# A change to a kernel

A Trainium2 kernel in raw Bass. Each change is traced through the code before it is run; then its result is given, and at the end why.

## The inputs

From the reference program:

~~~python
D_MODEL = 1024
BATCH = 1
SEQ = 1024
DEPTH = 1
GLA_HEADS = 4
GLA_KEY_DIM = D_MODEL // 2
GLA_VALUE_DIM = D_MODEL
GLA_HEAD_K = GLA_KEY_DIM // GLA_HEADS
GLA_HEAD_V = GLA_VALUE_DIM // GLA_HEADS
GATE_RANK = 16
GATE_NORMALIZER = 16.0
CHUNK = 64
POOL_GROUPS = 4
POOL_WIDTH = D_MODEL // 2
POOL_GROUP_W = POOL_WIDTH // POOL_GROUPS
POOL_OUT_GROUP_W = D_MODEL // POOL_GROUPS
POOL_WINDOWS = (2, 4, 8, 16)
N_BRANCHES = 2
D_FF = -(-8 * D_MODEL // (3 * 256)) * 256
IN_WIDTH = 2 * GLA_KEY_DIM + 2 * GLA_VALUE_DIM + 2 * GATE_RANK + POOL_WIDTH + N_BRANCHES * D_MODEL
EPS = 1e-6
ML_HEADS = 4
ML_QK = 64
ML_V = 128
ML_CONV = 4
ML_CHUNK = 64
MLA_HEADS = 8
MLA_NOPE = 64
MLA_ROPE = 32
MLA_V = 64
MLA_Q_RANK = 256
MLA_KV_RANK = 128
ROPE_THETA = 10000.0
Q_BLOCK = 128
D_FF_2 = 4 * D_MODEL
ML_WIDTH = ML_HEADS * ML_V
MLA_WIDTH = MLA_HEADS * MLA_V
MIX_WIDTH = ML_WIDTH + MLA_WIDTH
QK_COLS = 2 * ML_HEADS * ML_QK
GATE_COLS = 2 * ML_HEADS
_drawn_inputs = setup_inputs
def setup_inputs(seed=0):
    out = dict(first_inputs(seed))
    for name, value in second_inputs(seed + 1).items():
        if name != "x":
            out[name + "_2"] = value
    return out
def setup_inputs(seed=0):
    import zlib
    import numpy as np
    out = dict(_drawn_inputs(seed))
    spreads = {}
    factors = {'b_decay_fwd': 3.6,
     'b_decay_bwd': 3.493,
     'conv_b_2': 23.009,
     'q_norm_2': 6.955,
     'kv_norm_2': 4.3,
     'ml_head_norm_2': 8.0}
    for name, (base, spread) in spreads.items():
        noise = np.random.default_rng([zlib.crc32(name.encode()), seed]).standard_normal(out[name].shape)
        drawn = base * np.exp(spread * noise) if base else spread * noise
        out[name] = jnp.asarray(drawn.astype(out[name].dtype))
    for name, factor in factors.items():
        out[name] = (out[name] * factor).astype(out[name].dtype)
    return out
~~~

## The kernel

This version passes the check below. Parts that the changes do not touch are left out, as marked.

~~~python
import itertools
from contextlib import ExitStack
import concourse.bass as bass
from concourse import mybir
ALU = mybir.AluOpType
ACT = mybir.ActivationFunctionType
AX = mybir.AxisListType
F32 = mybir.dt.float32
F32R = mybir.dt.float32r
I32 = mybir.dt.int32
BF16 = mybir.dt.bfloat16
P = 128
D = 1024
T = 1024
KT = D // P
HALF = 512
EPS = 1e-6
GH = 4
C = T // P
D_FF = 2816
D_FF2 = 4096
# ... lines 22 to 28 stand in the diff
for _name, _n in VEC_ROWS:
# ... lines 30 to 32 left out
F2 = D_FF2 // P
# ... lines 34 to 45 left out
NORM_AT = {}
# ... lines 47 to 49 left out
    NORM_AT[_name] = _i
# ... lines 51 to 84 left out
RING = 4
# ... lines 86 to 92 stand in the diff
P2O = P2 + 4 * CH2
N_PAIR = P2O + 4 * CH2
P1_LAST, P2_LAST = P2 - 1, N_PAIR - 1
SEQ = [(p, r) for p, rs in ((0, (0, 3, 4, 1)), (1, (0, 3, 4)), (0, (2,)), (1, (1, 2)), (0, (5, 6)), (1, (5, 6)))
       for r in rs]
SEQ += [(p, r) for p in range(2, N_PAIR) for r in (FIRST if p == P2 else ORDER)]
N_SEQ = len(SEQ)
# ... lines 100 to 106 left out
LAST = {1: P1O - 1, 2: P1O + 3, 3: P1O + 7, 4: P2O - 1, 5: P2O + 3, 6: P2O + 7, 7: P2O + 11}
# ... lines 108 to 115 left out
    for first, versions, at, free in ((0, (1, 2, 3), [order.index(r) for r in range(7)], 7),
                                      (P2, (4, 5, 6, 7), [5, 1, 2, 0, 4, 3, 6], 7)):
# ... lines 118 to 125 left out
def done(p, r):
    return AT[p, r] + 1
# ... lines 128 to 132 left out
def posted(p, what):
    return POST_AT[p, what] + 1
# ... lines 135 to 155 left out
SEMS = ("in_sum in_hi in_lo in_product in_first in_post t_fresh t_gained "
# ... lines 157 to 165 left out
        "vh_t s_ready pt_ready pv_ready gates_loaded norm_row mv_loaded "
# ... lines 167 to 180 stand in the diff
         "kt_turned": ("yb_scaled", 8), "kw_made": ("o_sum", 8), "u_made": ("lat_sum", 4),
# ... lines 182 to 200 left out
BEFORE2 = {"b_hi": 12, "b_lo": 12, "t_made": 17, "t_hi": 16, "t_lo": 16, "h_floor": 3 * N_HID1,
           "h_square": 4 * N_HID1, "h_mixed": 4 * N_HID1,
           "hid_stored": (32 * ((N_HID1 + 1) // 2), 32 * (N_HID1 // 2))}
def two_block_kernel(nc, A, out):
    ctx = ExitStack()
    def dram(name, shape):
        return nc.dram_tensor(name, shape, F32, kind="Internal").ap()
# ... lines 208 to 218 left out
    w_down = A["w_down_2"][0].rearrange("(k p) n -> p k n", p=P)
    proj = dram("proj", (N_PROJ * P, T))
    proj2 = dram("proj2", (N_IN2 * P, T))
    o_d = dram("gla_out", (D, T))
    x_d = dram("x_feature_major", (D, T))
    x2_d = dram("x_block2", (D, T))
    x3_d = dram("x_after_mixer2", (D, T))
# ... lines 226 to 232 stand in the diff
        def sb(name, shape, dt=F32, c=ctx):
            return c.enter_context(nc.sbuf_tensor(name, shape, dt))
        S = {n: ctx.enter_context(nc.semaphore(n)) for n in SEMS}
        for n in PAIRED:
            S[n] = [ctx.enter_context(nc.semaphore(f"{n}{i}")) for i in range(2)]
        for n, (earlier, _) in {**LATER, **LATER_PAIRED}.items():
# ... lines 239 to 241 left out
        def count(name, *v):
            if name in ("op_landed", "x1_back"):
                return S[name][v[0]], (OPERANDS if name == "op_landed" else X1_BACK)[v[0]][1] + v[1]
            if len(v) == 2:
                return S[name][v[0]], LATER_PAIRED[name][1][v[0]] + v[1]
            return S[name], LATER[name][1] + v[0]
        def count2(name, *v):
            if len(v) == 2:
                return count(name, v[0], BEFORE2[name][v[0]] + v[1])
            return count(name, BEFORE2[name] + v[0])
        S["x_loaded"] = [ctx.enter_context(nc.semaphore(f"x_loaded{i}")) for i in range(C)]
        S["out_stored"], S["r_bc_loaded"] = S["x_loaded"][:4], S["x_loaded"][4:]
        PS = [ctx.enter_context(nc.psum_tensor(f"ps{i}", [P, T], F32)) for i in range(4)]
        acc = sb("acc", [P, KT, T])
# ... lines 256 to 261 left out
        ident = sb("ident", [P, P])
        ones = sb("ones", [P, P])
# ... lines 264 to 266 left out
        small = sb("small", [P, 64])
# ... lines 268 to 274 stand in the diff
            return bytok[:, i * C:(i + 1) * C].rearrange("p (c o) -> p c o", o=1)
        def by_tile(t):
            return t.rearrange("p (c t) -> p c t", c=C)
# ... lines 278 to 311 left out
        def at(name, shape, kb, dt=F32):
            return nc.alloc_sbuf_tensor_at(name, shape, dt, offset=LEFT + int(kb * KB))
        LEFT = 16512
        R0 = 75.5
# ... lines 316 to 329 left out
        wsums_ = {q: [at(f"sw_sum{q}_{i}", [P, 4 * P], kb) for i, kb in enumerate(kbs)] for q, kbs in sums_at.items()}
        first_, u2a, u2b, u3_ = [at(f"s_{n}", [P, HALF], kb) for n, kb in
                                 (("p0", R0 + 128), ("u2", R0 + 130), ("u2_of_1", R0 + 118), ("u3", 70))]
# ... lines 333 to 350 stand in the diff
        gq, gk, gv, gr = acc[:, 0, :], acc[:, 1, :], acc[:, 2:4, :], acc[:, 6:8, :]
# ... lines 352 to 354 left out
        def load_unit(sp, u, src, nk=KT, parts=None):
            if u.c >= 2:
                sp.wait_ge(S["w_split"], u.times(1, -1))
            dst = raw[:, u.par, 0:nk * P].rearrange("p (k c) -> p k c", k=nk)
            for (a, b, s_) in parts or [(0, P, src)]:
                sp.dma_start(dst[:, :, a:b], s_).then_inc(S["w_landed"][u.par], 16)
# ... lines 361 to 363 left out
        def load_head(sp, h, i, parts):
# ... lines 365 to 367 left out
            dst = raw[:, u.par, s].rearrange("p (k c) -> p k c", k=nk)
# ... lines 369 to 434 left out
        def norm_add(dve, name, k, src=None):
# ... lines 436 to 442 left out
                dve.tensor_copy(ssq[:, :], sq).then_inc(S["sq_added"], 1)
            else:
                dve.wait_ge(S["sq_added"], m)
                dve.tensor_tensor(ssq[:, :], ssq[:, :], sq, ALU.add).then_inc(S["sq_added"], 1)
# ... lines 447 to 460 left out
        def norm_sum(pe, name, nk, ps=2):
# ... lines 462 to 466 left out
        def norm_mean(dve, name, nk, ps=2):
# ... lines 468 to 475 left out
        def norm_root(act, name, dst, ps=2):
# ... lines 477 to 494 left out
        def store_dve(dve, u, first, before, pair=None):
# ... lines 496 to 641 left out
            dve.tensor_scalar(tok(0), tok(0), 1.0 / D, EPS, ALU.mult, ALU.add).then_inc(S["norm_mean"], 1)
# ... lines 643 to 1053 left out
            dve.tensor_scalar(mn[:, :], decay_bank(h, d)[:, :], col("b_decay_bwd" if d else "b_decay_fwd", h), 0.0,
                              ALU.add, ALU.min).then_inc(S["z_min"], 1)
# ... lines 1056 to 1419 left out
                    dve.tensor_tensor(t, t, gr[:, e, :], ALU.mult).then_inc(S["o_gate"], 1)
# ... lines 1421 to 1583 left out
        H1, H2 = slice(0, HALF), slice(HALF, T)
# ... lines 1585 to 1653 left out
                dve.tensor_copy(ssq[:, :], stage[:, 1, :]).then_inc(S["sq_added"], 1)
            else:
                dve.tensor_tensor(ssq[:, :], ssq[:, :], stage[:, 1, :], ALU.add).then_inc(S["sq_added"], 1)
# ... lines 1657 to 1831 left out
                dve.tensor_tensor(hidden(i, 0), bank(p, 4), rstd2[:, H1], ALU.mult).then_inc(S["s_post"], 1)
# ... lines 1833 to 1846 left out
                dve.tensor_tensor(hidden(i, 0), bank(p, 4), hidden(i, 0), ALU.mult).then_inc(S["s_post"], 1)
# ... lines 1848 to 1861 left out
            dve.tensor_scalar(tok(0), SUMS1[:, :, 0:1], 1.0 / D, EPS, ALU.mult, ALU.add).then_inc(S["norm_mean"], 1)
# ... lines 1863 to 1962 left out
                dve.tensor_copy(ssqA[:, :], sqa[:, :]).then_inc(S["sq_added"], 1)
            else:
                dve.wait_ge(S["sq_added"], m)
                dve.tensor_tensor(ssqA[:, :], ssqA[:, :], sqa[:, :], ALU.add).then_inc(S["sq_added"], 1)
# ... lines 1967 to 2029 left out
            dve.tensor_tensor(tok(1), tok(1), tok(0), ALU.mult).then_inc(S["norm_mean"], 1)
# ... lines 2031 to 2192 left out
        RP = slice(64, 128)
# ... lines 2194 to 2278 left out
            dve.tensor_tensor_scan(grow, on4, lf, 0.0, ALU.mult, ALU.add).then_inc(S["g_step"], 1)
            dve.wait_ge(S["g_step"], 1)
            dve.tensor_tensor(arow, ig, grow, ALU.subtract).then_inc(S["g_step"], 1)
            dve.tensor_tensor(rrow[0], grow, mrow, ALU.subtract).then_inc(S["g_step"], 1)
# ... lines 2283 to 2292 left out
            dve.tensor_scalar(cq[:, t, :], cb[:, t, 3:3 + T], col("conv_w_2", 12 + t), col("conv_b_2", t),
                              ALU.mult, ALU.add).then_inc(S["conv_step"], 1)
# ... lines 2295 to 2299 left out
        ROT, VTH = x4[:, 0, :], x4[:, 3, :]
        QK_SCALE = 96.0 ** -0.5
        qT = acc
        NQ = [(2 * a + s, i) for a in range(4) for i in range(C) for s in range(2)]
# ... lines 2304 to 2899 left out
        HT = (slice(0, HALF), slice(HALF, T))
# ... lines 2901 to 2974 left out
        def x3_turn(pe, t, n):
# ... lines 2976 to 2979 left out
            for c in range(4):
                a = t * HALF + c * P
                tr = pe.transpose(PS[3][:, m % 2 * HALF + c * P:m % 2 * HALF + (c + 1) * P],
# ... lines 2983 to 3094 left out
                dve.tensor_tensor(x, x, xrh[t][:, k, :], ALU.add).then_inc(S["x_added"], 1)
# ... lines 3096 to 3148 left out
        def pairs():
# ... lines 3150 to 3154 left out
            for c in range(len(HALF1)):
                for n1, n2 in OUT1:
                    out.append((w_f1o, (n1 * P, n2 * P), 8 * c, HALF1[c]))
            for c in range(CH2):
                for t in range(4):
# ... lines 3160 to 3166 stand in the diff
            return PAIRS[p][3]
        def hi_of(p, r):
            return (ophi if kh(p) == 4 else ophi3)[slot(p, r)]
        def lo_of(p, r):
            return (oplo if kh(p) == 4 else oplo3)[slot(p, r)]
        def fresh_of(p, r):
            return (fresh if kh(p) == 4 else fresh3)[slot(p, r)]
        def bank(p, r):
            b = BANK[r]
            return PS[2 * (p % 2) + b // 2][:, b % 2 * HALF:(b % 2 + 1) * HALF]
# ... lines 3177 to 3186 left out
        def pair_weights(sp, p):
            w, cols_, k0, n = PAIRS[p]
            if p == P2 + 2:
                sp.wait_ge(*count("s_product", done(P2, FIRST[-1])))
            elif p >= 2 and p not in (P2, P2 + 1):
# ... lines 3192 to 3197 stand in the diff
        def weight_block(p, r):
            t, n = raw_of(p), kh(p)
# ... lines 3200 to 3205 left out
        def weight_sums(pool, p, which):
# ... lines 3207 to 3209 left out
            if which == 1:
# ... lines 3211 to 3213 left out
                if p in (2, P2 + 1):
                    pool.wait_ge(S["rstd_ready"], NORM_AT["ffn" if p == 2 else "mlp"] + 1)
# ... lines 3216 to 3336 left out
        def product(pe, m):
# ... lines 3338 to 3350 left out
            for k in range(n):
                wh, wl = wshi[ring(m)][:, k * P:(k + 1) * P], wslo[ring(m)][:, k * P:(k + 1) * P]
                for i, (w, x) in enumerate(((wh, hi), (wh, lo), (wl, hi))):
                    mm = pe.matmul(out, w, x[:, k, :], start=(k == 0 and i == 0 and r < 4), stop=(k == n - 1 and i == 2),
                                   skip_group_check=r >= 4)
# ... lines 3356 to 3366 left out
            dve.tensor_tensor(u2_of(p)[:, :], bank(p, 1), first_[:, :], ALU.add).then_inc(S["s_post"], 1)
        def post_u3(dve, p):
            dve.wait_ge(*count("s_product", done(p, 2)))
            dve.wait_ge(*count("s_post", posted(p, "u2")))
            if p == 1:
                dve.wait_ge(*count("s_post", posted(0, "22")))
            dve.tensor_tensor(u3_[:, :], bank(p, 2), u2_of(p)[:, :], ALU.add).then_inc(S["s_post"], 1)
        def post_sum(dve, p, what, out):
            r, u = {"22": (3, u3_), "21": (5, u2_of(p)), "12": (6, p6_first if p == P2 else u2_of(p))}[what]
            dve.wait_ge(*count("s_product", done(p, r)))
            if (p, what) == (P2, "12"):
                dve.wait_ge(*count2("b_lo", 9))
            dve.wait_ge(*count("s_post", posted(p, "u3" if what == "22" else "u2")))
            dve.tensor_tensor(out, bank(p, r), u[:, :], ALU.add).then_inc(S["s_post"], 1)
        def pair_act(act, p, i):
            m = 7 * p + 4 + i
            if m < (M2 if p < P2 else N_SEQ):
                weight_hi(act, m)
        def next_lo(dve, p, i):
# ... lines 3386 to 3400 stand in the diff
                    sp.wait_ge(*count("s_post", posted(1, "12")))
# ... lines 3402 to 3410 stand in the diff
            act.activation(hi_of(first, r)[:, :, :], fresh_of(first, r)[:, :, :], ACT.Copy).then_inc(S["op_hi"], 1)
        def operand_lo(dve, w, r):
            first = LAST[w] + 1
            if (first, r) in FULL:
                dve.wait_ge(*count("s_product", done(first, r)))
            dve.wait_ge(*count("op_hi", 7 * (w - 1) + r + 1))
            dve.tensor_tensor(lo_of(first, r)[:, :, :], fresh_of(first, r)[:, :, :],
                              hi_of(first, r)[:, :, :].bitcast(F32), ALU.subtract).then_inc(S["op_lo"], 1)
# ... lines 3419 to 3446 left out
        def hidden(i, n):
            if i % 2 == 0:
                return hb0[0][:, n, :] if n < 5 else hb0[1][:, n - 5, :]
            return hb1[0][:, n, :] if n < 6 else hb1[1][:, 0, :]
        def hidden_store(sp, i, c, t):
            dst = hid_d[c * 28 * P:(c + 1) * 28 * P, :].rearrange("(r k p) t -> p r k t", r=7, k=4)[:, :, t, :]
            if i % 2 == 0:
                sp.dma_start(dst[:, 0:5, :], hb0[0][:, :, :]).then_inc(S["hid_stored"][0], 16)
                sp.dma_start(dst[:, 5:7, :], hb0[1][:, :, :]).then_inc(S["hid_stored"][0], 16)
            else:
                sp.dma_start(dst[:, 0:6, :], hb1[0][:, :, :]).then_inc(S["hid_stored"][1], 16)
                sp.dma_start(dst[:, 6:7, :], hb1[1][:, :, :]).then_inc(S["hid_stored"][1], 16)
        def mix(dve, h, n0, steps):
            for i in steps:
                o, x, y = ((3, 3, 0), (1, 6, 3), (2, 0, 1), (5, 4, 1))[i]
                if i in (1, 2):
                    dve.wait_ge(*count("h_mixed", n0 + i))
                dve.tensor_tensor(hidden(h, o), hidden(h, x), hidden(h, y), ALU.subtract).then_inc(S["h_mixed"], 1)
# ... lines 3465 to 3471 left out
        def x3_sp(sp, first, end):
            for m in range(first, end):
                t, n = m // KT, m % KT
                sp.wait_ge(S["x3_out"], m + 1)
# ... lines 3476 to 3479 left out
        def f2_sp(sp):
# ... lines 3481 to 3484 left out
            sp.wait_ge(S["unit_done"], U_END)
# ... lines 3486 to 3504 stand in the diff
                pair_low(pool, p)
        def f2_pe(pe):
# ... lines 3507 to 3522 left out
            for m in range(M2 + 7, N_SEQ):
                if m == M2 + 7:
# ... lines 3525 to 3547 stand in the diff
            weight_hi(act, M2 + 8)
# ... lines 3549 to 3554 left out
            parted_hi(act, 5)
# ... lines 3556 to 3620 stand in the diff
                parted_lo(dve, 5)
            next_lo(dve, p, 6)
            change_dve(dve, p, 7)
        def output_dve(dve, p):
            if p < P2:
                n1, n2 = OUT1[(p - P1O) % 4]
                fresh_sum, n_pre = False, 3 * (p - P1O)
            else:
                n1, n2 = OUT2[(p - P2O) % 4]
                fresh_sum, n_pre = p < P2O + 4, 3 * (P2 - P1O) + 3 * (p - P2O - 4)
            def pre(tile, half, src, what):
                dve.wait_ge(*count("s_post", posted(p, what)))
                a = acc[:, tile, half]
                dve.tensor_tensor(a, a, src[:, :], ALU.add).then_inc(S["s_pre"], 1)
            def post(r, tile, half, at_pre):
                a = acc[:, tile, half]
                dve.wait_ge(*count("s_product", done(p, r)))
# ... lines 3638 to 3659 stand in the diff
                pre(n1, H2, u2_of(p), "u2")
                pre(n2, H1, u2_of(p), "u2")
            post_u3(dve, p)
# ... lines 3663 to 3668 stand in the diff
            else:
                post(3, n2, H2, 3)
            next_lo(dve, p, 3)
            if P1_LAST - 3 < p < P1_LAST:
                fin_add(dve, 2 * (p - P1_LAST + 2))
# ... lines 3674 to 3681 stand in the diff
                dve.tensor_copy(acc[:, n1, H1], bank(p, 4)).then_inc(S["s_post"], 1)
            else:
                post(4, n1, H1, 0)
            next_lo(dve, p, 4)
            if fresh_sum:
# ... lines 3687 to 3698 stand in the diff
                post_sum(dve, p, "12", acc[:, n1, H2])
            else:
                post(6, n1, H2, 1)
# ... lines 3702 to 3705 left out
        def f2_dve(dve):
            for p in range(P2, P2O):
# ... lines 3708 to 3850 stand in the diff
            wup_sp(sp)
# ... lines 3852 to 3866 left out
        def _(pool):
# ... lines 3868 to 3884 left out
        def _(act):
# ... lines 3886 to 3899 left out
        def _(pe):
# ... lines 3901 to 3907 left out
            mla_pe(pe)
# ... lines 3909 to 3915 stand in the diff
# ... lines 3916 to 3954 left out
~~~

## The check

Each version is built for the chip and then run in the instruction-level simulator with its race detector on. The run must end, and the outputs must be finite and agree with the reference within bounds. A version can fail by a data race, a semaphore race, a deadlock, NaN or inf, wrong values, a read of memory that it has not written, or a refusal by the build. The simulator fills memory that was never written with NaN and refuses most reads of bytes that still belong to an earlier tile. The race detector takes semaphore waits and drains, with what follows from them, as order. Queue order serves between TensorE's matmuls and transposes, except in the row-tile case below; on another engine it does not order a compute instruction's write after an earlier compute instruction's read, whatever the distance. It also counts as data races, when nothing orders them, two engines on one PSUM bank and 32-partition quadrant, reads included; two matmuls from different row tiles of one tiling mode into one bank and quadrant; and two Pool instructions in which different Q7 cores both read or both write the same 16 partitions, the cores being counted from each operand's start partition. A wait on an engine's compute instruction covers its earlier compute instructions. Most reads of SBUF or PSUM bytes last written under another tensor's name are refused, padding included.

## Change 1, to the kernel above

~~~diff
--- before.py
+++ after.py
@@ -22,7 +22,7 @@
 BIG = 3.0e38
 VEC_ROWS = [("norm_mix", 8), ("gla_norm", 8), ("pool_scale", 8), ("norm_ffn", 8), ("norm_final", 8),
             ("norm_pre_mix_2", 8), ("norm_post_mix_2", 8), ("norm_pre_mlp_2", 8),
-            ("norm_post_mlp_2", 8), ("b_decay_fwd", 4), ("b_decay_bwd", 4), ("conv_w_2", 16),
+            ("b_decay_fwd", 4), ("b_decay_bwd", 4), ("conv_w_2", 16),
             ("conv_b_2", 4), ("ml_head_norm_2", 4), ("q_norm_2", 2), ("kv_norm_2", 1)]
 VEC = {}
 NVEC = 0
@@ -86,7 +86,7 @@
 HALF1 = (4, 4, 3)
 PAIRS1 = [(c, t) for c in range(3) for t in range(HALF1[c])]
 OUT1 = ((5, 6), (7, 0), (1, 2), (3, 4))
-OUT2 = ((0, 4), (1, 2), (5, 6), (3, 7))
+OUT2 = ((0, 4), (1, 5), (2, 6), (3, 7))
 P1O = 2 * len(PAIRS1)
 P2 = P1O + 4 * len(HALF1)
 CH2 = F2 // 8
@@ -167,14 +167,15 @@
         "f_log mq_stored qk_back qw_loaded c_made "
         "conv_silu mv_tok om_sig num_copied  h_rstd h_scaled h_turned h_gated  ml_consts "
         "m_step g_step conv_step st_w h_step mixm_lo am_t mv_t st_ready ho_ready "
-        " x_added out_t out_ev x3_turned x3_out lr_landed row_squared").split()
+        " x_added down_landed down_stored x3_turned x3_out lr_landed row_squared").split()
 PAIRED = ("half_ready o_back gab_loaded  r_stored stored unit_out w_landed x_back x1_spilled").split()
 LATER = {"sw_sum": ("z_log", 24), "sw_hi": ("e_ready", 32), "sw_lo": ("state_step", 56),
          "s_product": ("kv_ready", 16), "s_first": ("kdtok_ready", 8), "s_post": ("qk_weighted", 32),
          "s_pre": ("b_step", 24), "b_hi": ("vtok_ready", 8), "b_lo": ("la_ready", 8), "t_made": ("dec_ready", 8),
          "t_hi": ("osq_ready", 8), "t_lo": ("z_min", 8), "h_floor": ("o_norm", 16), "h_square": ("gates_sig", 16),
          "h_mixed": ("o_gate", 16), "op_hi": ("o_hi", 8), "op_lo": ("o_lo", 8), "y_gained": ("sc_ready", 8),
-         "out_row": ("kdt_ready", 8), "x3_squared": ("g_step", 4), "x3_summed": ("conv_step", 16),
+         "out_row": ("kdt_ready", 8), "down_mixed": ("o_gate", 16 + 4 * len(PAIRS1)), "gain_landed": ("conv_silu", 4),
+         "x3_squared": ("g_step", 4), "x3_summed": ("conv_step", 16),
          "logs_summed": ("xt_tr", 8), "logs_exp": ("xt_ev", 8), "qw_exp": ("vec_t", 2),
          "conv_loaded": ("norm_row", 18),
          "qw_zero": ("consts_ready", 7), "qw_made": ("f_log", 3), "ones_set": ("yb_ready", 8),
@@ -226,7 +227,12 @@
     r_d = dram("mlstm_log_weights", (2 * 4, T))
     e_d = dram("attention_inverse_sums", (8, P))
     mq_d = dram("mlstm_q_k", (4 * P, T))
-    hid_d = dram("hidden2", (CH2 * 7 * 4 * P, HALF))
+    hid_d = dram("hidden1", (len(HALF1) * 7 * 4 * P, HALF))
+    hid2_d = dram("hidden2", (D_FF2, T))
+    down_d = dram("down_differences", (CH2 * 4 * 4 * P, HALF))
+    hid2 = hid2_d.rearrange("(k p) t -> p k t", p=P)
+    hid2_tiles = hid2_d.rearrange("(c h k p) t -> c k p h t", h=2, k=4, p=P)
+    down_tiles = A["w_down_2"][0].rearrange("(c h k p) n -> c k p h n", h=2, k=4, p=P)
     def tile_of(t, j, n=1):
         return t[j * P:(j + n) * P, :].rearrange("(k p) t -> p k t", p=P)
     with ctx:
@@ -268,7 +274,7 @@
         emcol = sb("emcol", [P, 32])
         bytok = sb("bytok", [P, 6 * C])
         gg = sb("gg", [P, KT])
-        esum = sb("exponential_sums", [P, 120])
+        esum = sb("exponential_sums", [P, 128])
         def col(name, k):
             return cols[:, VEC[name] + k:VEC[name] + k + 1]
         def tok(i):
@@ -333,18 +339,18 @@
         hb0 = [at("hidden_blocks0", [P, 5, HALF], 4), at("hidden_blocks1", [P, 2, HALF], 16)]
         hb1 = [at("hidden_blocks2", [P, 6, HALF], 20), at("hidden_blocks3", [P, 1, HALF], 14)]
         rstd2 = at("rstd2", [P, T], 0)
+        hb2 = [at("hidden_rows0", [P, 2, T], 4), at("hidden_rows1", [P, 2, T], 20)]
+        wdown = [at("down_low_rows", [P, T], 12), at("down_high_rows", [P, T], 28)]
         sqa, sqb_, ssqA, ssqB = [at(n, [P, T], R0 + kb) for n, kb in
                                  (("sq_a", 32), ("sq_b", 36), ("sq_sum_a", 40), ("sq_sum_b", 28))]
         raw_in2, whi_in2, wlo_in2 = (at("w_raw_in2", [P, KT * P], R0 + 12), at("w_hi_in2", [P, KT * P], R0 + 60, F32R),
                                      at("w_lo_in2", [P, KT * P], R0 + 44, F32R))
         g1hi, g1lo = at("g1hi", [P, KT, T], R0 + 64, F32R), at("g1lo", [P, KT, T], R0 + 96, F32R)
         negg = emcol[:, 0:KT]
-        sqe, ssqe = at("sq_end", [P, 2, T], R0), at("sq_sum_end", [P, T], R0 + 8)
-        ytok = at("y_turned", [P, KT, C, P], R0 + 48)
-        x3t = at("x_by_token", [P, C, T], R0 + 96)
-        orow = at("out_rows", [P, 4, T], R0 + 80)
+        gain_row, sqe = at("gain_rows", [P, T], R0), at("sq_end", [P, T], R0 + 4)
+        x3_ring = [at(f"x_by_token{i}", [P, T], R0 + kb) for i, kb in enumerate((8, 12, 64, 68))]
+        ylast = at("y_last", [P, 2, T], R0 + 48)
         mask_row = at("mask_row", [P, T], R0 + 128)
-        ylast = at("y_last", [P, 2, HALF], R0 + 16)
         o_tile = [kd[:, :], kdtok[:, :, :].rearrange("p c t -> p (c t)")]
         oback = [acc[:, a, :] for a in range(6)] + o_tile
         O_ORDER = (0, 1, 2, 3, 4, 6, 7, 5)
@@ -3160,7 +3166,7 @@
                     out.append((w_up, ((8 * c + t) * P, (8 * c + 4 + t) * P), 0, 4))
             for c in range(CH2):
                 for n1, n2 in OUT2:
-                    out.append((w_down, (n1 * P, n2 * P), 8 * c, 4))
+                    out.append((hid2, (n1 * P, n2 * P), 8 * c, 4))
             return out
         PAIRS = pairs()
         def kh(p):
@@ -3192,6 +3198,9 @@
                 sp.wait_ge(*count("sw_lo", parted(AT[p - 2, 6])))
                 if (p - 2, 5) in FULL:
                     sp.wait_ge(*count("s_product", done(p - 2, 5)))
+            if p >= P2O and (p - P2O) % 4 == 0:
+                for i in range(2):
+                    sp.wait_ge(*count2("hid_stored", i, 32 * ((p - P2O) // 4 + 1)))
             for i, c0 in enumerate(cols_):
                 sp.dma_start(raw_of(p)[:, i, :, :], w[:, k0:k0 + 2 * n, c0:c0 + P])\
                   .then_inc(S["sw_landed"][p % 2], 16)
@@ -3386,15 +3395,17 @@
             m = 7 * p + 4 + i
             if m < (M2 if p < P2 else N_SEQ) and low_on_dve(m):
                 weight_lo(dve, m)
+        DOWN_BLOCK = {0: (0, H1), 4: (1, H1), 6: (1, H2)}
+        DOWN_DIFF = (2, 3, 5, 1)
         def operand_load(sp, w, r):
             c = w - 1 if w < 4 else w - 4
             first = LAST[w] + 1
             if r == 0:
-                for i in range(2):
-                    if w < 4:
+                if w < 4:
+                    for i in range(2):
                         sp.wait_ge(*count("hid_stored", i, 32 * min(2 * c + 2, (N_HID1 + 1 - i) // 2)))
-                    else:
-                        sp.wait_ge(*count2("hid_stored", i, 64 * (c + 1)))
+                else:
+                    sp.wait_ge(S["down_stored"], 32 * 4 * (c + 1))
                 if c:
                     sp.wait_ge(*count("s_product", done(LAST[w - 1], 6)))
                 elif w == 1:
@@ -3402,9 +3413,15 @@
             else:
                 sp.wait_ge(*count("s_product", done(LAST[w], r - 1)))
             row = (7 * c + r) * 4 * P
-            sp.dma_start(fresh_of(first, r)[:, :, :],
-                         hid_d[row:row + kh(first) * P, :].rearrange("(k p) t -> p k t", p=P))\
-              .then_inc(S["op_landed"][r], 16)
+            if w < 4:
+                src = hid_d[row:row + kh(first) * P, :].rearrange("(k p) t -> p k t", p=P)
+            elif r in DOWN_BLOCK:
+                i, half = DOWN_BLOCK[r]
+                src = w_down[:, 8 * c + 4 * i:8 * c + 4 * i + 4, half]
+            else:
+                row = (4 * c + DOWN_DIFF.index(r)) * 4 * P
+                src = down_d[row:row + 4 * P, :].rearrange("(k p) t -> p k t", p=P)
+            sp.dma_start(fresh_of(first, r)[:, :, :], src).then_inc(S["op_landed"][r], 16)
         def operand_hi(act, w, r):
             first = LAST[w] + 1
             act.wait_ge(*count("op_landed", r, 16 * w))
@@ -3486,19 +3503,40 @@
             pair_weights(sp, P2 + 1)
             x3_sp(sp, 6, 2 * KT)
             for p in range(P2, N_PAIR):
-                q = p - 1 - P2 if p < P2O else p - 2 - P2
+                q = p - 1 - P2
                 if p == P2O - 1:
                     for r in range(1, 4):
                         operand_load(sp, CHANGES[p], r)
-                if 0 <= q < P2O - P2 and p != P2O:
-                    sp.wait_ge(*count2("h_mixed", 4 * (q + 1)))
-                    hidden_store(sp, q, q // 4, q % 4)
+                if 0 <= q < P2O - P2:
+                    sp.wait_ge(*count2("h_square", 4 * (q + 1)))
+                    sp.dma_start(hid2_tiles[q // 4, q % 4], hb2[q % 2][:, :, :]).then_inc(S["hid_stored"][q % 2], 16)
+                    down_load(sp, q)
                 change_sp(sp, p)
-            for h in range(2):
-                sp.wait_ge(*count("s_product", done(P2_LAST, 2 + h)))
-                sp.dma_start(x3t[:, 4 * h:4 * h + 4, :],
-                             x3_d[4 * h * P:(4 * h + 4) * P, :].rearrange("(c p) d -> p c d", p=P))\
-                  .then_inc(S["x3_back"][h], 16)
+                if 0 <= q < P2O - P2:
+                    down_store(sp, q)
+                if p >= N_PAIR - 4:
+                    end_rows_sp(sp, p - N_PAIR + 4)
+        def down_load(sp, q):
+            if q:
+                sp.wait_ge(S["down_stored"], 32 * q)
+            for i in range(2):
+                sp.dma_start(wdown[i][:, :], down_tiles[q // 4, q % 4][:, i, :]).then_inc(S["down_landed"], 16)
+        def down_store(sp, q):
+            c, k = q // 4, q % 4
+            sp.wait_ge(*count("down_mixed", 4 * (q + 1)))
+            dst = down_d[16 * c * P:16 * (c + 1) * P, :].rearrange("(r k p) t -> p r k t", r=4, k=4)[:, :, k, :]
+            for i in range(2):
+                sp.dma_start(dst[:, 2 * i:2 * i + 2, :], wdown[i][:, :].rearrange("p (r t) -> p r t", r=2))\
+                  .then_inc(S["down_stored"], 16)
+        def down_mix(dve, q, steps):
+            blocks = {r: wdown[i // 2][:, HT[i % 2]] for i, r in enumerate(DOWN_DIFF)}
+            if steps[0] == 0:
+                dve.wait_ge(S["down_landed"], 32 * (q + 1))
+            for i in steps:
+                o, y = ((3, 2), (1, 3), (2, 1), (5, 1))[i]
+                if i in (1, 2, 3):
+                    dve.wait_ge(*count("down_mixed", 4 * q + min(i, 2)))
+                dve.tensor_tensor(blocks[o], blocks[o], blocks[y], ALU.subtract).then_inc(S["down_mixed"], 1)
         def f2_pool(pool):
             for p in range(P2 + 1, N_PAIR):
                 pair_sums(pool, p)
@@ -3525,23 +3563,17 @@
                     pe.wait_ge(S["rstd_ready"], NORM_AT["mlp"] + 1)
                     pe.wait_ge(S["x3_out"], 2 * KT)
                 (product_fp32 if SEQ[m] in FULL else product)(pe, m)
-                if m in (N_SEQ - 6, N_SEQ - 5, N_SEQ - 3):
-                    n = 2 * (N_SEQ - 6, N_SEQ - 5, N_SEQ - 3).index(m)
-                    end_turn(pe, n)
-                    end_turn(pe, n + 1)
-                if m == N_SEQ - 2:
-                    end_turn_block(pe, 0)
-                    end_turn_block(pe, 1)
-                    end_sum(pe, 0)
-                    end_turn_block(pe, 2)
         def square_act(act, p, which):
             q = p - P2
             if which == 1:
                 act.wait_ge(*count("s_post", posted(p, "11")))
             else:
                 act.wait_ge(*count2("h_floor", 3 * q + (1, None, 2, 3)[which]))
-            b = hidden(q, (6, 0, 4, 3)[which])
+            b = hidden2(q, (6, 0, 4, 3)[which])
             act.activation(b, b, ACT.Square).then_inc(S["h_square"], 1)
+        def hidden2(q, n):
+            i = (0, 3, 4, 6).index(n)
+            return hb2[q % 2][:, i // 2, HT[i % 2]]
         def f2_act(act):
             parted_hi(act, 1)
             weight_hi(act, M2 + 7)
@@ -3556,65 +3588,58 @@
             square_act(act, P2, 2)
             square_act(act, P2, 3)
             for p in range(P2 + 1, N_PAIR):
+                if N_PAIR - 4 < p:
+                    end_squares(act, p - 1)
                 first_act(act, p)
                 for i in range(7):
                     pair_act(act, p, i)
-                    if i == 0 and N_PAIR - 4 < p:
-                        end_squares(act, p - 1)
                     change_act(act, p, i)
                     if p < P2O and i in (3, 4, 5):
                         square_act(act, p, i - 3)
-                    if p == P2_LAST:
-                        if i in (3, 4):
-                            end_block_act(act, i - 3)
-                        if i in (1, 2, 4):
-                            for n in range(2):
-                                end_evict(act, 2 * (1, 2, 4).index(i) + n)
+                    if p == P2_LAST and i in (3, 4):
+                        end_block_square(act, i - 3)
                 if p < P2O:
                     square_act(act, p, 3)
-        def mix2_dve(dve, q, steps):
-            dve.wait_ge(*count2("h_square", 4 * q + 4))
-            mix(dve, q, BEFORE2["h_mixed"] + 4 * q, steps)
         def hidden_dve(dve, p):
             q = p - P2
             def floor(i, n, t):
                 dve.wait_ge(*count("s_post", posted(p, ("22", "21", "12")[i])))
-                dve.scalar_tensor_tensor(out=hidden(q, n), in0=hidden(q, n), scalar=0.0, in1=rstd2[:, t],
+                dve.scalar_tensor_tensor(out=hidden2(q, n), in0=hidden2(q, n), scalar=0.0, in1=rstd2[:, t],
                                          op0=ALU.max, op1=ALU.mult).then_inc(S["h_floor"], 1)
             next_lo(dve, p, 0)
             post_u2(dve, p)
-            if q:
-                mix2_dve(dve, q - 1, (0, 1))
-            else:
+            if not q:
                 dve.wait_ge(*count2("b_hi", 13))
                 dve.wait_ge(*count("s_post", posted(p, "u2")))
                 dve.tensor_tensor(p6_first[:, :], p6_first[:, :], u2_of(p)[:, :], ALU.add).then_inc(S["b_lo"], 1)
                 parted_lo(dve, 6)
             next_lo(dve, p, 1)
             post_u3(dve, p)
-            if q:
-                mix2_dve(dve, q - 1, (2, 3))
-            else:
+            if not q:
                 parted_lo(dve, 1)
                 dve.wait_ge(S["rstd_ready"], NORM_AT["mlp"] + 1)
             next_lo(dve, p, 2)
             if q >= 2:
-                dve.wait_ge(*count2("hid_stored", q % 2, 32 * (q // 2)))
-            post_sum(dve, p, "22", hidden(q, 6))
+                dve.wait_ge(*count2("hid_stored", q % 2, 16 * (q // 2)))
+            post_sum(dve, p, "22", hidden2(q, 6))
             floor(0, 6, H2)
             next_lo(dve, p, 3)
             change_dve(dve, p, 4)
             dve.wait_ge(*count("s_product", done(p, 4)))
-            dve.scalar_tensor_tensor(out=hidden(q, 0), in0=bank(p, 4), scalar=0.0, in1=rstd2[:, H1],
+            dve.scalar_tensor_tensor(out=hidden2(q, 0), in0=bank(p, 4), scalar=0.0, in1=rstd2[:, H1],
                                      op0=ALU.max, op1=ALU.mult).then_inc(S["s_post"], 1)
             next_lo(dve, p, 4)
             if not q:
                 parted_lo(dve, 2)
-            post_sum(dve, p, "21", hidden(q, 4))
+            if q:
+                down_mix(dve, q - 1, (0, 1))
+            post_sum(dve, p, "21", hidden2(q, 4))
             floor(1, 4, H1)
             next_lo(dve, p, 5)
             change_dve(dve, p, 6)
-            post_sum(dve, p, "12", hidden(q, 3))
+            if q:
+                down_mix(dve, q - 1, (2, 3))
+            post_sum(dve, p, "12", hidden2(q, 3))
             floor(2, 3, H2)
             if not q:
                 parted_lo(dve, 3)
@@ -3638,22 +3663,26 @@
                 if at_pre:
                     dve.wait_ge(*count("s_pre", n_pre + at_pre))
                 dve.tensor_tensor(a, bank(p, r), a, ALU.add).then_inc(S["s_post"], 1)
+            t = p - 1 - (N_PAIR - 4)
+            if t >= 0:
+                for e in (2 * t, 2 * t + 1):
+                    end_gain(dve, e)
+                for e in (2 * t, 2 * t + 1):
+                    end_inverse(dve, e)
+                end_row(dve, 2 * t)
             next_lo(dve, p, 0)
             if p == P1O + 1:
                 mix1_dve(dve, N_HID1 - 1, (0, 1))
-            if p == P2O + 1:
-                mix2_dve(dve, P2O - P2 - 1, (0, 1))
             change_dve(dve, p, 1)
             post_u2(dve, p)
             next_lo(dve, p, 1)
             if p == P1O + 1:
                 mix1_dve(dve, N_HID1 - 1, (2, 3))
-            if p == P2O + 1:
-                mix2_dve(dve, P2O - P2 - 1, (2, 3))
-            if p == P2O:
-                dve.wait_ge(*count2("hid_stored", 0, 32 * ((P2O - P2) // 2)))
-            if p == P2O + 2:
-                dve.wait_ge(*count2("hid_stored", 1, 32 * ((P2O - P2) // 2)))
+            if p in (P2O + 1, P2O + 2):
+                for i in range(2):
+                    dve.wait_ge(*count2("hid_stored", i, 16 * ((P2O - P2) // 2)))
+            if p == P2O + 3:
+                dve.wait_ge(S["down_stored"], 32 * (P2O - P2))
             if 0 <= p - P1O < 4:
                 dve.wait_ge(*count("x1_back", p - P1O, 32 if p == P1O + 1 else 16))
             if not fresh_sum:
@@ -3663,6 +3692,8 @@
             next_lo(dve, p, 2)
             if not fresh_sum:
                 pre(n2, H2, u3_, "u3")
+            if t >= 0:
+                end_row(dve, 2 * t + 1)
             change_dve(dve, p, 3)
             if fresh_sum:
                 post_sum(dve, p, "22", acc[:, n2, H2])
@@ -3674,8 +3705,12 @@
             if p == P1_LAST:
                 for n in range(3):
                     fin_lo(dve, n)
-            if N_PAIR - 4 < p:
-                end_adds(dve, p - 1)
+            if p == N_PAIR - 4:
+                dve.memset(end_eps, EPS).then_inc(S["norm_mean"], 1)
+            if p == P2O:
+                down_mix(dve, P2O - P2 - 1, (0, 1, 2, 3))
+            if p == P2_LAST:
+                end_block_gain(dve, 0)
             change_dve(dve, p, 4)
             if fresh_sum:
                 dve.wait_ge(*count("s_product", done(p, 4)))
@@ -3687,12 +3722,14 @@
                 post_sum(dve, p, "21", acc[:, n2, H1])
             else:
                 if p == P2_LAST:
-                    end_block_adds(dve)
+                    end_block_gain(dve, 1)
+                    end_bias(dve, 0)
+                    end_bias(dve, 1)
                 post(5, n2, H1, 2)
             if p == P2_LAST:
-                end_gain(dve, 2)
-                end_scale(dve, 0)
-                end_rows(dve, 0, 2)
+                end_block_gain(dve, 2)
+                end_inverse(dve, 6)
+                end_row(dve, 6)
             next_lo(dve, p, 5)
             change_dve(dve, p, 6)
             if fresh_sum:
@@ -3708,143 +3745,105 @@
                 hidden_dve(dve, p)
             for p in range(P2O, N_PAIR):
                 output_dve(dve, p)
-        TURNS = [n for pair in OUT2[:3] for n in pair]
         POST = SQ_BASE["post_mlp"]
+        MEAN0, ROOT0 = 3 * NORM_AT["post_mlp"] + 1, NORM_AT["post_mlp"]
+        END_TILES = [n for pair in OUT2[:3] for n in pair] + [OUT2[3][1], OUT2[3][0]]
+        BLOCKS = ((6, 1, "22"), (7, 0, "11"), (6, 0, "21"), (7, 1, "12"))
+        end_eps = small[:, 49:50]
+        def square_of(e):
+            return bytok[:, e:e + 1]
+        def first_sums(e):
+            return bytok[:, 2 + e:3 + e]
+        def bias_of(e):
+            return bytok[:, 10 + e:11 + e] if e >= 6 else end_eps
+        def deviation(e):
+            return bytok[:, 24 + e:25 + e]
+        def inverse_of(e):
+            return bytok[:, 32 + e:33 + e]
+        def y_row(e):
+            return acc[:, END_TILES[e], :] if e < 6 else ylast[:, e - 6, :]
+        def x3_row(e):
+            return x3_ring[e % 2 if e < 6 else e - 4][:, :]
+        def end_root(act, e):
+            act.wait_ge(S["sq_done"], POST + (e + 1 if e < 6 else e + 3))
+            act.wait_ge(S["norm_mean"], MEAN0 if e < 6 else MEAN0 + e + 1)
+            act.activation(deviation(e), square_of(e), ACT.Sqrt, scale=1.0 / D, bias=bias_of(e)).then_inc(S["rstd_ready"], 1)
         def end_squares(act, p):
             t = p - N_PAIR + 4
             act.wait_ge(*count("s_post", posted(p, "12")))
-            for i, k in enumerate(OUT2[t]):
-                m = POST + 2 * t + i
-                act.wait_ge(S["sq_added"], m - 1)
-                act.activation(sqe[:, m % 2, :], acc[:, k, :], ACT.Square).then_inc(S["sq_done"], 1)
-            for k in OUT2[t]:
-                act.wait_ge(S["sq_done"], POST + 2 * t + 2)
-                act.activation(acc[:, k, :], acc[:, k, :], ACT.Copy, scale=col("norm_post_mlp_2", k))\
-                   .then_inc(S["y_gained"], 1)
-        def end_adds(dve, p):
-            for i in range(2):
-                m = POST + 2 * (p - N_PAIR + 4) + i
-                dve.wait_ge(S["sq_done"], m + 1)
-                dve.wait_ge(S["sq_added"], m)
-                if m == POST:
-                    ins = dve.tensor_copy(ssqe[:, :], sqe[:, m % 2, :])
-                else:
-                    ins = dve.tensor_tensor(ssqe[:, :], ssqe[:, :], sqe[:, m % 2, :], ALU.add)
-                ins.then_inc(S["sq_added"], 1)
-        def end_turn(pe, n):
-            if n == 0:
-                pe.wait_ge(*count("s_post", posted(P2_LAST - 1, "12")))
-            if n >= 2:
-                pe.wait_ge(S["out_ev"], n - 1)
-            pe.wait_ge(*count("y_gained", n + 1))
-            src = acc[:, TURNS[n], :]
-            for c in range(C):
-                tr = pe.transpose(PS[n % 2][:, c * P:(c + 1) * P], src[:, c * P:(c + 1) * P], ident[:, :])
-            tr.then_inc(S["out_t"], 1)
-        def end_evict(act, n):
-            act.wait_ge(S["out_t"], n + 1)
-            if n == 0:
-                act.wait_ge(*count("s_product", done(P2_LAST, 1)))
-            act.activation(ytok[:, TURNS[n], :, :], PS[n % 2][:, :].rearrange("p (c d) -> p c d", c=C), ACT.Copy)\
-               .then_inc(S["out_ev"], 1)
-        BLOCKS = ((7, 1, "22", 0), (3, 0, "11", 1), (7, 0, "21", 0), (3, 1, "12", 1))
-        def block_square(i):
-            return sqe[:, i // 2, HT[BLOCKS[i][1]]]
-        def block_gained(i):
-            k, h = BLOCKS[i][:2]
-            return acc[:, k, HT[h]] if i < 2 else ylast[:, i - 2, :]
+            for e in (2 * t, 2 * t + 1):
+                if e:
+                    act.wait_ge(S["sq_done"], POST + e)
+                act.activation(sqe[:, :], acc[:, END_TILES[e], :], ACT.Square, accum_out=square_of(e)).then_inc(S["sq_done"], 1)
+            for e in (2 * t, 2 * t + 1):
+                end_root(act, e)
         def end_block_square(act, i):
-            k, h, part = BLOCKS[i][:3]
+            e, h, part = BLOCKS[i]
             act.wait_ge(*count("s_post", posted(P2_LAST, part)))
-            act.wait_ge(S["sq_added"], POST + 6)
-            act.activation(block_square(i), acc[:, k, HT[h]], ACT.Square).then_inc(S["sq_done"], 1)
-        def end_block_act(act, i):
-            k, h = BLOCKS[i][:2]
-            end_block_square(act, i)
-            act.wait_ge(S["sq_done"], POST + 7 + i)
-            act.activation(acc[:, k, HT[h]], acc[:, k, HT[h]], ACT.Copy, scale=col("norm_post_mlp_2", k))\
+            act.wait_ge(S["sq_done"], POST + 6 + i)
+            act.activation(sqe[:, HT[h]], acc[:, END_TILES[e], HT[h]], ACT.Square,
+                           accum_out=first_sums(e) if i < 2 else square_of(e)).then_inc(S["sq_done"], 1)
+        def end_gain(dve, e):
+            dve.wait_ge(S["sq_done"], POST + e + 1)
+            dve.wait_ge(*count("gain_landed", 16))
+            dve.tensor_tensor(y_row(e), y_row(e), gain_row[:, :], ALU.mult).then_inc(S["y_gained"], 1)
+        def end_block_gain(dve, i):
+            e, h, part = BLOCKS[i]
+            dve.wait_ge(*count("s_post", posted(P2_LAST, part)))
+            dve.wait_ge(*count("gain_landed", 16))
+            dve.tensor_tensor(y_row(e)[:, HT[h]], acc[:, END_TILES[e], HT[h]], gain_row[:, HT[h]], ALU.mult)\
                .then_inc(S["y_gained"], 1)
-        def end_block_adds(dve):
-            for i in range(2):
-                s = ssqe[:, HT[BLOCKS[i][1]]]
-                dve.wait_ge(S["sq_done"], POST + 7 + i)
-                dve.wait_ge(S["sq_added"], POST + 6 + i)
-                dve.tensor_tensor(s, s, block_square(i), ALU.add).then_inc(S["sq_added"], 1)
-        def end_gain(dve, i):
-            k, h, part = BLOCKS[i][:3]
-            dve.wait_ge(*count("s_post", posted(P2_LAST, part)))
-            dve.tensor_scalar(block_gained(i), acc[:, k, HT[h]], col("norm_post_mlp_2", k), None, ALU.mult)\
-               .then_inc(S["y_gained"], 1)
-        def end_turn_block(pe, i):
-            h, b = BLOCKS[i][1], BLOCKS[i][3]
-            if i < 2:
-                pe.wait_ge(S["out_ev"], 5 + i)
-            pe.wait_ge(*count("y_gained", 7 + i))
-            for c in range(4):
-                tr = pe.transpose(PS[b][:, (4 * h + c) * P:(4 * h + c + 1) * P],
-                                  block_gained(i)[:, c * P:(c + 1) * P], ident[:, :])
-            tr.then_inc(S["out_t"], 1)
-        def end_evict_block(act, i):
-            k, h, _, b = BLOCKS[i]
-            act.wait_ge(S["out_t"], 7 + i)
-            act.activation(ytok[:, k, 4 * h:4 * h + 4, :], PS[b][:, HT[h]].rearrange("p (c d) -> p c d", c=4), ACT.Copy)\
-               .then_inc(S["out_ev"], 1)
-        def end_sum(pe, h):
-            pe.wait_ge(S["sq_added"], POST + 8)
-            pe.wait_ge(*count("s_post", posted(P2_LAST, "11")))
-            for n, src in enumerate((ssqe[:, HT[h]], block_square(2 + h))):
-                if n:
-                    pe.wait_ge(S["sq_done"], POST + 9 + h)
-                for c in range(4):
-                    mm = pe.matmul(PS[2][:, (4 * h + c) * P:(4 * h + c + 1) * P], src[:, c * P:(c + 1) * P], ones[:, :],
-                                   start=(n == 0 and c == 0), stop=(n == 1), skip_group_check=True)
-            mm.then_inc(S["norm_sum"], 1)
-        def end_root(act, h):
-            act.wait_ge(S["norm_mean"], 3 * NORM_AT["post_mlp"] + 2 * h + 2)
-            act.activation(tok(0)[:, 4 * h:4 * h + 4, :], tok(0)[:, 4 * h:4 * h + 4, :], ACT.Sqrt)\
-               .then_inc(S["rstd_ready"], 1)
-        def end_scale(dve, h):
-            n = NORM_AT["post_mlp"]
-            s = tok(0)[:, 4 * h:4 * h + 4, :]
-            dve.wait_ge(S["norm_sum"], 2 * n + 1 + h)
-            dve.tensor_scalar(s, by_tile(PS[2][:, :])[:, 4 * h:4 * h + 4, 0:1], 1.0 / D, EPS, ALU.mult, ALU.add)\
-               .then_inc(S["norm_mean"], 1)
-            dve.wait_ge(S["norm_mean"], 3 * n + 2 * h + 1)
-            dve.reciprocal(s, s).then_inc(S["norm_mean"], 1)
-        def end_rows(dve, first, n):
-            for c in range(first, first + n):
-                dve.wait_ge(S["rstd_ready"], NORM_AT["post_mlp"] + 1 + c // 4)
-                dve.wait_ge(S["out_ev"], 9 + c // 4)
-                dve.wait_ge(*count("x3_back", c // 4, 16))
-                if c >= 4:
-                    dve.wait_ge(S["out_stored"][c % 4], 16 + 16)
-                dve.scalar_tensor_tensor(out=orow[:, c % 4, :].rearrange("p (k d) -> p k d", k=KT),
-                                         in0=ytok[:, :, c, :], scalar=bytok[:, c:c + 1],
-                                         in1=x3t[:, c, :].rearrange("p (k d) -> p k d", k=KT),
-                                         op0=ALU.mult, op1=ALU.add).then_inc(S["out_row"], 1)
+        def end_bias(dve, i):
+            e = BLOCKS[i][0]
+            dve.wait_ge(S["sq_done"], POST + 7 + i)
+            dve.tensor_scalar(bias_of(e), first_sums(e), 1.0 / D, EPS, ALU.mult, ALU.add).then_inc(S["norm_mean"], 1)
+        def end_inverse(dve, e):
+            dve.wait_ge(S["rstd_ready"], ROOT0 + e + 1)
+            dve.reciprocal(inverse_of(e), deviation(e)).then_inc(S["norm_mean"], 1)
+        def end_row(dve, e, h=None):
+            a = slice(0, T) if h is None else HT[h]
+            dve.wait_ge(*count("y_gained", e + 1 if e < 6 else e + 3))
+            dve.wait_ge(S["norm_mean"], MEAN0 + (e + 1 if e < 6 else e + 3))
+            dve.wait_ge(*count("x3_back", e % 2, 16 * (e // 2 + 1)))
+            dve.scalar_tensor_tensor(out=y_row(e)[:, a], in0=y_row(e)[:, a], scalar=inverse_of(e), in1=x3_row(e)[:, a],
+                                     op0=ALU.mult, op1=ALU.add).then_inc(S["out_row"], 1)
+        def x3_load(sp, e):
+            sp.dma_start(x3_row(e), x3_d[END_TILES[e] * P:(END_TILES[e] + 1) * P, :]).then_inc(S["x3_back"][e % 2], 16)
+        def row_store(sp, n, e, a=slice(0, T)):
+            sp.wait_ge(*count("out_row", n + 1))
+            sp.dma_start(out[0, END_TILES[e] * P:(END_TILES[e] + 1) * P, a], y_row(e)[:, a]).then_inc(S["out_stored"][n % 4], 16)
+        def end_rows_sp(sp, t):
+            if t == 0:
+                sp.wait_ge(*count("s_product", done(N_PAIR - 5, 6)))
+                sp.dma_start(gain_row[:, :], A["norm_post_mlp_2"][0].rearrange("(o n) -> o n", o=1).to_broadcast([P, T]))\
+                  .then_inc(S["gain_landed"], 16)
+                for e in range(2):
+                    x3_load(sp, e)
+                return
+            if t == 3:
+                sp.wait_ge(*count("s_product", done(P2_LAST, 0)))
+                for e in (6, 7):
+                    x3_load(sp, e)
+            for e in (2 * t - 2, 2 * t - 1):
+                row_store(sp, e, e)
+                if t < 3:
+                    x3_load(sp, e + 2)
         def end_act(act):
             end_block_square(act, 2)
-            end_evict_block(act, 0)
-            end_evict_block(act, 1)
-            end_root(act, 0)
-            end_evict_block(act, 2)
+            end_root(act, 6)
             end_block_square(act, 3)
-            end_root(act, 1)
-            end_evict_block(act, 3)
-        def end_pe(pe):
-            end_sum(pe, 1)
-            end_turn_block(pe, 3)
+            end_root(act, 7)
         def end_dve(dve):
-            end_gain(dve, 3)
-            end_rows(dve, 2, 2)
-            end_scale(dve, 1)
-            end_rows(dve, 4, 4)
+            end_block_gain(dve, 3)
+            end_inverse(dve, 7)
+            for h in range(2):
+                end_row(dve, 7, h)
         def end_sp(sp):
-            for c in range(C):
-                sp.wait_ge(*count("out_row", c + 1))
-                sp.dma_start(out[0, c * P:(c + 1) * P, :], orow[:, c % 4, :]).then_inc(S["out_stored"][c % 4], 16)
+            row_store(sp, 6, 6)
+            for h in range(2):
+                row_store(sp, 7 + h, 7, HT[h])
             for i in range(4):
-                sp.wait_ge(S["out_stored"][i], 16 + 16 * C // 4)
+                sp.wait_ge(S["out_stored"][i], 16 + 16 * ((9 + 3 - i) // 4))
         @block.sync
         def _(sp):
             start_sp(sp)
@@ -3909,7 +3908,6 @@
             mlstm_pe(pe)
             wo2_pe(pe)
             f2_pe(pe)
-            end_pe(pe)
         @block.vector
         def _(dve):
             start_dve(dve)
~~~

### Trace

1. Hunks in order.
- `VEC_ROWS` drops `norm_post_mlp_2` (8 columns).
- `OUT2` is repaired to (0,4),(1,5),(2,6),(3,7).
- Semaphores `out_t`, `out_ev` go; `down_landed`, `down_stored`, `down_mixed` and `gain_landed` come.
- DRAM `hid_d` shrinks; `hid2_d` and `down_d` are added. `esum` grows 120 to 128.
- `hb2`, `wdown`, `gain_row`, `sqe`, `x3_ring` and `ylast` are placed.
- Last-stage pairs take `hid2` as weights, with new waits in `pair_weights`. `operand_load` reads `w_down` or `down_d`.
- `f2_sp` stores whole rows and calls `down_load`, `down_store`, `end_rows_sp`. PE turns are removed. `square_act` and `hidden_dve` use `hidden2`; `mix2_dve` goes and `down_mix` comes.
- `output_dve` has new tile waits and the row-wise norm. The end functions are rewritten, and `end_pe` is removed.

2. Are the small tensors after `cols` shifted? If `cols` is NVEC wide, it loses 32 bytes and `esum` gains 32: 107 to 99 columns (428 to 396 bytes) against 480 to 512. The sum stays 908 bytes. Lines 30 to 32 and the vector load are left out.

3. Does the algebra survive swapping operands? In `down_mix`, block 2 starts as B11, 3 as B12, 5 as B21, 1 as B22. The steps give B12-B11; then B22-B12+B11; then B11 minus that; then B21 minus that. The old `mix` list gives the same four. The waits are 4q+1 for step 1 and 4q+2 for steps 2 and 3, so each read or overwrite on VectorE follows a semaphore. The direct blocks 0, 4, 6 are (low,H1), (high,H1), (high,H2), matching `DOWN_BLOCK`.

4. Store geometry. `hid2_tiles[q//4, q%4]` addresses rows (8c+4h+k)P. `hidden2` puts n=0,3 in row h=0 and n=4,6 in h=1, which are the two columns of the w_up pair. Chunk c of `hid2` needs q=4c..4c+3: two stores of 16 per parity, so 32(c+1) in `pair_weights`. The last chunk asks 128 per parity, and 16 stores give 8 each. These agree.

5. Can `hb2` be overwritten early? q=2 waits 16 on parity 0, q=15 waits 112 on parity 1: all earlier stores of that parity. Each store waits `h_square` 4(q+1), so squares are in too.

6. Does `wdown` cycle without deadlock? For q=0, SyncE loads after `h_square` 4; VectorE mixes in pair P2+1; SyncE stores at `down_mixed` 4. For q=7, the load waits `down_stored` 224. For q=15, SyncE loads in iteration P2O, VectorE mixes after its fourth product and SyncE then stores. `down_landed` 32(q+1) cannot be reached by a later load, since that load waits for the store. `change_sp` stands before `down_store`; its body is left out, but `pair_weights(sp, P2 + 1)` before the loop suggests that weights run a pair ahead.

7. The operands r=1..3 of version 4 have no explicit `down_stored` wait. Are they ordered? They are issued in iteration P2O-1, after `down_load(sp, 13)` waited 416 on the same SyncE, far over the 128 of chunk 0. Version 7 needs 512, waited in its r=0 load.

8. acc reuse. The old hid_stored waits fit acc tile k lying at 4k KB. Then `hb2` covers tiles 1,2 and 5,6, and `wdown` tiles 3 and 7. P2O writes 0 and 4: rstd2 readers are VectorE's own, covered by its waits on `s_post`. P2O+1 and +2 wait both hid_stored counts of 128; P2O+3 waits `down_stored` 512. What still reads acc tile 2, at 8-12 KB, while P2 runs is in left-out lines.

9. The region at R0. Rotating the printed slots [5,1,2,0,4,3,6], free 7, through versions 4 to 7 gives r0 slot 4, r1 slot 3, free slot 0. With 16 KB slots, `gain_row`, `sqe` and ring 0,1 sit in slot 0, freed at `done(N_PAIR - 5, 6)`, which is waited. Ring 2,3 at R0+64 and 68 is slot 4, freed at `done(P2_LAST, 0)`, waited. `ylast` is in slot 3, written after products 1 and 3 of the last pair.

10. Norm counters. The memset gives MEAN0; six inverses give MEAN0+6; biases +7, +8; inverses +9, +10. Roots 6 and 7 wait +7 and +8; rows 6 and 7 wait +9 and +10. Squares run POST+1..+6, blocks +7..+10. Gains run 1..6, then 7..10. All match. `bytok` indices reach 39 of 48. The final `out_stored` waits count 3,2,2,2 stores for nine stores, correct.

11. Now the x3 ring semaphores: `x3_load` increments `S["x3_back"][e % 2]` by 16. Loads 0,2,4,6 share semaphore 0. Load 2 comes after `row_store(0)`, which waits `out_row` 1, hence after VectorE saw load 0 land. Load 4 likewise follows row 2. Is load 6 likewise after row 4?
At t=3 the code runs `sp.wait_ge(*count("s_product", done(P2_LAST, 0)))`, then `x3_load(sp, 6)` and `(7)`, and only afterwards `row_store(sp, 4, 4)` waits `out_row` 5. The previous SyncE work at t=2 issued loads 4 and 5 and waited for neither.

12. Does product (P2_LAST, 0) imply load 4's landing? The first instruction that waits for it is `end_row(dve, 4)`, at the head of `output_dve(P2_LAST)`. The weight of product 0 was made at `next_lo(dve, p, 3)` of the pair before, since m = 7p+4+i; the earliest product fed after `end_row(4)` is number 4. Its bank was last used two pairs back. No printed line links the two.
So with the semaphore at 32 over its base, load 4 and load 6 can both be in flight. VectorE's wait for 48 can be met by load 6's 16, or by a mixture; the Trainium skill warns that completion is not FIFO and that, with two DMAs in flight on one semaphore, a wait can pass before the earlier has fully landed. Loads 5 and 7 have the same fault on semaphore 1: `end_row(dve, 5)` waits 48 while load 7 may supply it.

13. Other DMA semaphores: `gain_landed` has one DMA of 16 over conv_silu 4 (the base's total is left out); `down_landed` always waits for both of its loads. No further mixed count appears.

14. Weighing. Algebra, slots and counts agree where printed. The fault met first is the `x3_back` wait for 48, which two unordered DMA increments can meet. It follows from issue structure rather than from timing, so a race detector should report it even though load 4 would usually land long before. A data race on `x3_ring[0]` is the same fault seen otherwise. The forecast is a semaphore race at the last pair.

Verdict before the run: it fails with a semaphore race (chance of passing: 22 in 100).

### Result

The version failed with a semaphore race.

~~~text
SemaphoreRace: DVE (I-25265) waits for semaphore $230 half_ready0 >= 56, which can be met by SP (I-1325) (incremented it to 56) and also by SP (I-1330) (incremented it to 72): on hardware the wait may pass after either.
~~~

## Trying a fix

Steps 11, 12 and 14 found it. `half_ready0` is likely the semaphore under `x3_back` 0, with a base of 8: 56 is 8 + 48, the wait of `end_row(dve, 4)`. I-1325 is then load 4 and I-1330, reaching 72, load 6. Loads 5 and 7 share the slip.

~~~diff
--- before.py
+++ after.py
@@ -3823,10 +3823,7 @@
             if t == 3:
                 sp.wait_ge(*count("s_product", done(P2_LAST, 0)))
-                for e in (6, 7):
-                    x3_load(sp, e)
             for e in (2 * t - 2, 2 * t - 1):
                 row_store(sp, e, e)
-                if t < 3:
-                    x3_load(sp, e + 2)
+                x3_load(sp, e + 2)
         def end_act(act):
             end_block_square(act, 2)
~~~

Load 6 now follows SyncE's wait for `out_row` 5 and load 7 the one for 6, so each comes after VectorE's `x3_back` wait for 48. The product wait still frees their slot. No deadlock is in sight: rows 4 and 5 need only loads 4 and 5, and row 6 comes later. Counts and the order of stores stay. What remains is a second fault in left-out lines, such as `change_sp` or the region under `wdown`, which this early stop may have hidden. Chance of passing: 66 in 100.

The patched version passed the check.

The run confirms that issuing loads 6 and 7 behind `row_store` 4 and 5 removes the race and deadlocks nothing; the patched version was not run on a chip. The patch cures the fault with a little more order than needed: load 6 can no longer be in flight while row 4 is computed, nor load 7 while row 4 or 5 is. A SyncE wait for `x3_back` at 48 before each load would also order them. The base of 8 was a guess at left-out lines, and the feared hidden fault did not show.

## Why change 1 failed

The rule, for DMA loads in flight on one semaphore: a wait for a count holds only if an increment that it does not count is ordered after the wait, or after the increments that it does count. Before the change each `x3_back` semaphore took one load, waited at 16, so nothing could stand in for it. The Trainium skill's DMA page gives the chip's side: with two DMAs in flight on one semaphore, a wait can pass before the earlier has fully landed. Row 4 could then add stale bytes from its x3 buffer (not run; the window is likely narrow).

The trace in hindsight. The forecast was right, by the right cause. Steps 11 and 12 decided it: product (P2_LAST, 0) frees the buffers but does not imply that load 4 landed. Step 12's twin, loads 5 and 7, is not named by the message; the patch orders it too. Step 13's claim that no further mixed count appears is borne out by the patched version, which changes only when loads 6 and 7 are issued. Step 9 rested on left-out lines for the slot rotation, step 8 left the readers of 8 to 12 KB open, and step 6 left `change_sp` unseen; the patched version, which keeps those lines, settles them for this check.

To carry over. When DMA loads are prefetched through a ring on shared semaphores, check each load that some wait on that semaphore does not count: it must be ordered after that wait, or after the landing of the loads that the wait counts. Loads that every wait counts together, as on `down_landed`, need no order between them. A wait that only frees the destination buffer does not give that order.
